# A change to a kernel

A Trainium2 kernel in Tile for eight cores. Each change is traced through the code before it is run; then its result is given, and at the end why.

## The inputs

From the reference program:

~~~python
D_MODEL = 1024
BATCH = 1
SEQ = 2048
DEPTH = 1
CHUNK = 64
N_HEADS_TOTAL = 16
HEAD_DIM = D_MODEL // N_HEADS_TOTAL
N_HEADS_A = 4
LEFT_CHUNKS = 8
BAND = (LEFT_CHUNKS + 1) * CHUNK
MAX_REL = 128
N_HEADS_B = 4
Q_BLOCK = 128
N_HEADS_C = 8
DECAY_LORA = D_MODEL // 16
AAA_LORA = D_MODEL // 16
GATE_LORA = D_MODEL // 8
WIDTH_A = N_HEADS_A * HEAD_DIM
WIDTH_B = N_HEADS_B * HEAD_DIM
WIDTH_C = N_HEADS_C * HEAD_DIM
MIX_WIDTH = WIDTH_A + WIDTH_B + WIDTH_C
COLS_A = 3 * WIDTH_A
COLS_B = 3 * WIDTH_B + N_HEADS_B
COLS_C = 3 * WIDTH_C + DECAY_LORA + AAA_LORA + GATE_LORA
IN_COLS = COLS_A + COLS_B + COLS_C
C_SPLITS = [int(s) for s in np.cumsum([WIDTH_C, WIDTH_C, WIDTH_C, DECAY_LORA, AAA_LORA])]
D_FF = ((8 * D_MODEL // 3 + 127) // 128) * 128
CONV_W = 3
RMS_EPS = 1e-6
LNX_EPS = 64e-5
NEG_INF = -1e30
kernel_name = "hybrid_chunked_fox_rwkv7_convglu"
_drawn_inputs = setup_float32
def setup_float32(seed: int = 0) -> dict:
    key = jax.random.key(0)
    ks = iter(jax.random.split(key, 32))
    nrm = lambda shape, s: jax.random.normal(next(ks), shape, jnp.float32) * s
    L = DEPTH
    return {
        "x": jax.random.normal(next(ks), (BATCH, SEQ, D_MODEL), jnp.float32),
        "mix_norm_g": 1.0 + nrm((L, D_MODEL), 0.02),
        "w_in": nrm((L, D_MODEL, IN_COLS), D_MODEL ** -0.5),
        "q_norm_a": 1.0 + nrm((L, HEAD_DIM), 0.02),
        "k_norm_a": 1.0 + nrm((L, HEAD_DIM), 0.02),
        "rel_bias": nrm((L, N_HEADS_A, 2 * MAX_REL + 1), 0.5),
        "q_norm_b": 1.0 + nrm((L, HEAD_DIM), 0.02),
        "k_norm_b": 1.0 + nrm((L, HEAD_DIM), 0.02),
        "forget_bias": 3.0 + nrm((L, N_HEADS_B), 0.5),
        "shift_mu": jax.random.uniform(next(ks), (L, COLS_C), jnp.float32),
        "w0": -2.0 + nrm((L, WIDTH_C), 0.5),
        "w2": nrm((L, DECAY_LORA, WIDTH_C), 0.5 * DECAY_LORA ** -0.5),
        "a0": nrm((L, WIDTH_C), 0.1),
        "a2": nrm((L, AAA_LORA, WIDTH_C), AAA_LORA ** -0.5),
        "g2": nrm((L, GATE_LORA, WIDTH_C), GATE_LORA ** -0.5),
        "k_k": 0.85 + nrm((L, N_HEADS_C, HEAD_DIM), 0.05),
        "k_a": 1.0 + nrm((L, N_HEADS_C, HEAD_DIM), 0.05),
        "r_k": nrm((L, N_HEADS_C, HEAD_DIM), 0.1),
        "lnx_g": 1.0 + nrm((L, WIDTH_C), 0.02),
        "lnx_b": nrm((L, WIDTH_C), 0.02),
        "w_out": nrm((L, MIX_WIDTH, D_MODEL), MIX_WIDTH ** -0.5),
        "ffn_norm_g": 1.0 + nrm((L, D_MODEL), 0.02),
        "w_up": nrm((L, D_MODEL, 2 * D_FF), D_MODEL ** -0.5),
        "conv_w": nrm((L, CONV_W, D_FF), CONV_W ** -0.5),
        "conv_b": nrm((L, D_FF), 0.02),
        "w_down": nrm((L, D_FF, D_MODEL), D_FF ** -0.5),
    }
def setup_float32(seed=0):
    import zlib
    import numpy as np
    out = dict(_drawn_inputs(seed))
    spreads = {}
    factors = {'mix_norm_g': 3.333,
     'q_norm_a': 8.0,
     'k_norm_a': 8.0,
     'rel_bias': 3.243,
     'q_norm_b': 8.0,
     'k_norm_b': 8.0,
     'w2': 2.832,
     'a0': 3.545,
     'k_k': 7.831,
     'lnx_g': 8.0,
     'lnx_b': 7.6,
     'ffn_norm_g': 3.843,
     'conv_b': 5.876}
    for name, (base, spread) in spreads.items():
        noise = np.random.default_rng([zlib.crc32(name.encode()), seed]).standard_normal(out[name].shape)
        drawn = base * np.exp(spread * noise) if base else spread * noise
        out[name] = __import__('jax').numpy.asarray(drawn.astype(out[name].dtype))
    for name, factor in factors.items():
        out[name] = (out[name] * factor).astype(out[name].dtype)
    return out
def setup_inputs():
    return {k: jnp.asarray(v).astype(jnp.bfloat16) for k, v in setup_float32(0).items()}
~~~

## The kernel

This version passes the check below. Parts that the changes do not touch are left out, as marked.

~~~python
from concourse import mybir
import concourse.bass as bass
from concourse.masks import make_identity
AF = mybir.ActivationFunctionType
OP = mybir.AluOpType
AX = mybir.AxisListType
bf = mybir.dt.bfloat16
f32 = mybir.dt.float32
NEG = -1e30
GROUPS = [list(range(8))]
EIGHT = ("core_a", "core_b", "hbm")
FOUR = ("core_a", "core_b")
def input_shard_spec():
    return {
# ... lines 15 to 20 left out
        "g2": (None, None, EIGHT),
# ... lines 22 to 27 left out
def kernel(tc, ins, outs):
    nc = tc.nc
    T = 2048
    DC = 1024
    pid = nc.partition_id()
    par = pid % 2
    hd = pid // 2
    def mm(out, l, r, start=True, stop=True):
        nc.tensor.matmul(out, l, r, start=start, stop=stop)
    x_d = ins["x"][0]
    w_in = ins["w_in"][0]
    mu_d = ins["shift_mu"][0]
    import contextlib
    est = contextlib.ExitStack()
    cst = est.enter_context(tc.sbuf_pool(name="cst", bufs=1))
    big = est.enter_context(tc.sbuf_pool(name="big", bufs=1))
    ps = est.enter_context(tc.psum_pool(name="ps", bufs=1))
    dr = est.enter_context(tc.tile_pool(name="dr", bufs=1, space=bass.MemoryType.DRAM))
    ACT = mybir.EngineType.Activation
    NOSYNC = mybir.DependencyInfo(mybir.DependencyClass.NoSync, mybir.DependencyReason.DATA)
    turn = [0]
    TAGB = {"r": 3, "s": 3, "o": 2}
    def pst(tag=None, dt=f32):
        if tag is None:
            tag = "rsorsors"[turn[0] % 8]
            turn[0] += 1
        return ps.tile([128, 512 if dt == f32 else 1024], dt, tag=tag, name="pst" + tag, bufs=TAGB[tag])
    def at(off, shape, dt, name, bufs=1):
        return big.tile(shape, dt, name=name, tag=name, offset=off, bufs=bufs)
    NF = 22
    FF = 2816
    R1, RO, R2, RD, RX = 0, 45056, 61440, 106496, 151552
    xT = at(0, [128, 8, T + 16], bf, "xT")
# ... lines 61 to 69 left out
    epsm = at(R2 + 24576, [128, T], bf, "epsm")
# ... lines 71 to 73 left out
    vrows2 = cst.tile([96, 128], bf, name="vrows2")
    grow = cst.tile([8, 128], bf, name="grow")
    lo, hi = slice(0, 64), slice(64, 128)
    def wload(eng, W, dst, width, src):
        eng.dma_start(out=W[:, :, dst:dst + width], in_=wv[:, :, src])
    def xload(h):
        for kt in range(8):
            nc.sync.dma_start(out=xT[:, kt, 16 + 1024 * h:16 + 1024 * h + 1024],
                              in_=x_d[1024 * h:1024 * h + 1024, 128 * kt:128 * kt + 128], transpose=True)
    CB = 1540
    v2 = lambda src: src.unsqueeze(0)
    SP = mybir.EngineType.SP
    with tc.manual_schedule(engines={SP}):
        xload(0)
        wload(nc.sync, Wk, 0, 64, bass.ds(hd * 64 + 256, 64))
        wload(nc.sync, Wk, 64, 64, bass.ds(hd * 64 + 768 + 256, 64))
        xload(1)
        wload(nc.sync, Wl, 0, 256, slice(CB + 1536, CB + 1792))
        wload(nc.sync, Wq, 0, 64, bass.ds(hd * 64, 64))
        wload(nc.sync, Wq, 64, 64, bass.ds(hd * 64 + 768, 64))
        nc.sync.dma_start(out=vrows2[0:8, :], in_=ins["ffn_norm_g"][0].rearrange("(k p) -> k p", p=128))
        nc.sync.dma_start(out=vrows2[8:74, :], in_=ins["conv_w"][0].rearrange("i (k p) -> (i k) p", p=128))
        nc.sync.dma_start(out=vrows2[74:96, :], in_=ins["conv_b"][0].rearrange("(k p) -> k p", p=128))
# ... lines 97 to 100 left out
    region = contextlib.ExitStack()
    region.enter_context(tc.manual_schedule(engines={ACT, DVE, PE}))
    pool_region = contextlib.ExitStack()
    pool_region.enter_context(tc.manual_schedule(engines={POOL}))
    nc.scalar.dma_start(out=grow[:], in_=ins["mix_norm_g"][0].rearrange("(k p) -> k p", p=128))
    for i, dst in ((0, 0), (1, 64)):
        wload(nc.scalar, Wrk, dst, 64, bass.ds(pid * 64 + (CB + 512 * i), 64))
    wload(nc.scalar, Wv, 0, 64, bass.ds(pid * 64 + (CB + 1024), 64))
    wload(nc.scalar, Wv, 64, 64, bass.ds(hd * 64 + 512, 64))
    wload(nc.scalar, Wv, 128, 64, bass.ds(hd * 64 + 768 + 512, 64))
    wload(nc.scalar, Wv, 192, 1, bass.ds(hd + 1536, 1))
    nc.scalar.preload_act_table_set("natural_log_exp_and_others")
    ident = cst.tile([128, 128], bf, name="ident")
    make_identity(nc, ident[:])
    for row, s_ in enumerate((mu_d[bass.ds(pid * 64, 64)], mu_d[bass.ds(pid * 64 + 512, 64)], ins["w0"][0], ins["a0"][0],
                              ins["k_k"][0, 0], ins["k_a"][0, 0], ins["r_k"][0, 0])):
        gd(out=vrows[row:row + 1, 0:64], in_=v2(s_))
    gd(out=vrows[7:9, :], in_=mu_d[1536:1792].rearrange("(k p) -> k p", p=128))
    for row, n_ in ((9, "k"), (10, "q")):
        gd(out=vrows[row:row + 1, 0:64], in_=v2(ins[n_ + "_norm_a"][0]))
        gd(out=vrows[row:row + 1, 64:128], in_=v2(ins[n_ + "_norm_b"][0]))
    w2s = cst.tile([128, 64], bf, name="w2s")
    gd(out=w2s[0:64, :], in_=ins["w2"][0])
    gd(out=w2s[64:128, :], in_=ins["a2"][0])
# ... lines 125 to 132 left out
    def level_masks(ns):
      for n in ns:
          m = cst.tile([128, 128], bf, name=f"lev{n}")
          h = n // 2
          nc.gpsimd.memset(m[:], 0.0)
          v = m[:].rearrange("p (a b) -> p a b", b=n)
          nc.gpsimd.memset(v[:, :, 0:h], 1.0)
          nc.gpsimd.affine_select(out=v, in_=v, compare_op=OP.is_ge, fill=0.0, base=-h, pattern=[[-n, 128 // n], [0, n]], channel_multiplier=1)
          nc.gpsimd.affine_select(out=v, in_=v, compare_op=OP.is_ge, fill=0.0, base=n - 1, pattern=[[n, 128 // n], [0, n]], channel_multiplier=-1)
          nc.gpsimd.tensor_tensor(m[:], m[:], ident[:], op=OP.add)
          lev[n] = m
    nc.vector.memset(xT[:, :, 0:16], 0.0)
# ... lines 145 to 155 left out
    vf = cst.tile([128, 115], f32, name="vf")
# ... lines 157 to 159 left out
    def fold(W, act=False):
        for kt in range(8):
            if act:
                nc.scalar.activation(W[:, kt, :], W[:, kt, :], AF.Copy, scale=vf[:, kt:kt + 1])
            else:
                nc.vector.tensor_scalar(W[:, kt, :], W[:, kt, :], vf[:, kt:kt + 1], None, op0=OP.mult)
# ... lines 166 to 179 left out
    ks = at(RX + 34688, [128, 1024], bf, "ks")
# ... lines 181 to 183 left out
    xres = cst.tile([128, 8, 258], bf, name="xres")
# ... lines 185 to 187 left out
    def shift(dst, src, mcol, n0, n1):
        nc.vector.tensor_scalar(dst[:, n0:n1], src[:, 1 + n0:1 + n1], vo[:, mcol - 8:mcol - 7], None, op0=OP.mult)
        nc.vector.scalar_tensor_tensor(dst[:, n0:n1], src[:, n0:n1], vf[:, mcol:mcol + 1], dst[:, n0:n1], op0=OP.mult, op1=OP.add)
    def evac_rk(tb, prk):
        c0 = 512 * tb
        rb = rinv[:, 1 + c0:513 + c0]
        hf, o = tb // 2, (tb % 2) * 512
        nc.vector.tensor_tensor(kr[64 * hf:64 * hf + 64, 1 + o:513 + o], prk[64:128, :], rb[64:128, :], op=OP.mult)
        nc.vector.tensor_tensor(rr[64 * hf:64 * hf + 64, 1 + o:513 + o], prk[0:64, :], rb[0:64, :], op=OP.mult)
        if tb == 1:
            nc.vector.tensor_copy(kr[64:128, 0:1], kr[0:64, 1024:1025])
            nc.vector.tensor_copy(rr[64:128, 0:1], rr[0:64, 1024:1025])
    def rinv_of(tb, pp):
        c0 = 512 * tb
        nc.scalar.activation(rinv[:, 1 + c0:513 + c0], pp[:], AF.Ln, scale=1.0 / 1024, bias=epsb[:, 1:2])
        nc.scalar.activation(rinv[:, 1 + c0:513 + c0], rinv[:, 1 + c0:513 + c0], AF.Exp, scale=-0.5)
    def epsm_of(tb, pp):
        nc.vector.tensor_scalar(epsm[:, 512 * tb:512 * tb + 512], pp[:], 1e-6 / 1024, 1e-12, op0=OP.mult, op1=OP.add)
    def rT_of(tb):
        c0 = 512 * tb
# ... lines 208 to 210 left out
        nc.vector.tensor_copy(rTs[tb][:], pr[:, 0:4])
    def values(tt):
        pv = pst("s")
        for kt in range(8):
            mm(pv[:, 0:193], xT[:, kt, 16 + 128 * tt:144 + 128 * tt], Wv[:, kt, :], start=(kt == 0), stop=(kt == 7))
        sc = rTs[tt // 4][:, tt % 4:tt % 4 + 1]
        nc.scalar.activation(vt[:, tt, :], pv[:, 0:64], AF.Copy, scale=sc)
        nc.scalar.activation(vAB[:, tt, :, 0:64], pv[:, 64:192].rearrange("p (a b) -> p a b", b=64), AF.Copy, scale=sc)
        nc.vector.tensor_scalar(fz[:, tt:tt + 1], pv[:, 192:193], sc, None, op0=OP.mult)
    def squares(h, dve):
        xq = at(R2, [128, 8, 1024], bf, "xq")
        for kt in range(8):
            xs = xT[:, kt, 16 + 1024 * h:1040 + 1024 * h]
# ... lines 224 to 228 left out
    def ss_mm(pp, xq, kt, i):
        mm(pp[:], ones[:], xq[:, kt, 512 * i:512 * i + 512], start=(kt == 0), stop=(kt == 7))
    def rk_mm(pp, kt, tb):
        mm(pp[:], Wrk[:, kt, :], xT[:, kt, 16 + 512 * tb:528 + 512 * tb], start=(kt == 0), stop=(kt == 7))
    def lora_mm():
        pw = [pst("s"), pst("s")]
        for i in range(2):
            proj(pw[i][:, 0:257], Wl, 128 * i, lambda kt: xT[:, kt, bass.ds(pid * 256 + 15, 257)])
        return pw
    def lora(pw):
        ro = rinv[:, bass.ds(pid * 256, 257)]
        for i in range(2):
            nc.vector.tensor_tensor(lown[:, i, :], pw[i][:, 0:257], ro, op=OP.mult)
            nc.vector.tensor_scalar(lsh[:, i, :], lown[:, i, 1:257], vo[:, 7 + i:8 + i], None, op0=OP.mult)
            nc.vector.scalar_tensor_tensor(lsh[:, i, :], lown[:, i, 0:256], vf[:, 15 + i:16 + i], lsh[:, i, :], op0=OP.mult, op1=OP.add)
# ... lines 244 to 249 left out
        with tc.collective(replica_groups=GROUPS, shared_outs=dst, sems=2) as cc:
            n_ = [cc.remote_dma_broadcast_einops(dst[i], lsh[:, i, :], remote_sem=cc.sems[i], repeat="R p c -> S p R c") for i in range(2)]
            for i in range(2):
                cc.wait_inc(cc.sems[i], n_[i], acquire=[dst[i]])
    ld = at(RD + 18432, [128, 8, 129], f32, "ld")
    av = at(RD + 22560, [128, 8, 128], bf, "av")
    def gates(q):
        pz = pst("r")
        pa_ = pst("r")
        for hf in range(2):
            cc0 = 1024 * hf + 512 * q
            mm(pz[64 * hf:64 * hf + 64, :], w2s[0:64, :], was[0:64, cc0:cc0 + 512])
# ... lines 262 to 270 stand in the diff
            eps_ap = eps_ap.rearrange("p i o t -> p i (o t)")
            mm(p2[:].rearrange("p (i t) -> p i t", t=128), blk[:], eps_ap, start=False, stop=True)
# ... lines 273 to 290 stand in the diff
        pq = pst("s")
        own = xT[:, :, 16:16 + T].rearrange("p k (i two t) -> p k i two t", two=2, t=128)
        for kt in range(8):
# ... lines 294 to 301 stand in the diff
    cl = at(RD + 26720, [128, 8, 129], f32, "cl")
    E5 = float(-0.6065306597126334)
    cm = cst.tile([128, 8], f32, name="cm")
    P = at(RD + 30848, [128, 8, 129], bf, "P")
    Pi = at(RD + 32928, [128, 8, 128], bf, "Pi")
    kq = at(RD + 34976, [128, 1024], bf, "kq")
    ksq = at(RD + 37024, [128, 1024], bf, "ksq")
    k2 = at(RD + 39072, [128, 1024], bf, "k2")
    AR = at(RD, [128, 8, 2, 128], bf, "AR")
    Bt = at(RD + 4096, [128, 8, 128], bf, "Bt")
    Kt = at(RD + 6144, [128, 8, 128], bf, "Kt")
    V = at(RD + 8192, [128, 16, 64], bf, "V")
# ... lines 314 to 319 left out
    def vmix(q):
        sl = slice(8 * q, 8 * q + 8)
        nc.gpsimd.tensor_tensor(vs1[:, sl, :], vt[:, sl, :], omr[:].unsqueeze(1).to_broadcast([128, 8, 64]), op=OP.mult)
        nc.gpsimd.tensor_tensor(vs2[:, sl, :], vt[:, sl, :], rows[:, 0:1, :].to_broadcast([128, 8, 64]), op=OP.mult)
    def vshift(q):
        vq = V[:, 8 * q:8 * q + 8, :]
        sl = slice(8 * q, 8 * q + 8)
        pv = pst("s")
        sl = slice(8 * q, 8 * q + 8)
        fl = lambda t_: t_.rearrange("p a b -> p (a b)")
        mm(pv[:], ident[:], fl(vs1[:, sl, :]), start=True, stop=False)
        mm(pv[:], shm[:], fl(vs2[:, sl, :]), start=False, stop=False)
        f0 = 64 if q == 0 else 0
        mm(pv[:, f0:], shb[:], fl(vs2[:, 8 * q - (q > 0):8 * q + 7, :]), start=False, stop=True)
        nc.scalar.activation(vq, pv[:].rearrange("p (a b) -> p a b", b=64), AF.Copy)
        m_ = vm[:, 8 * q:8 * q + 8]
        nc.vector.reduce_sum(m_, vq, axis=AX.X)
        nc.vector.tensor_scalar(m_, m_, 1.0 / 64, None, op0=OP.mult)
        nc.gpsimd.tensor_tensor(Vc[:, 8 * q:8 * q + 8, :], vq, m_.unsqueeze(2).to_broadcast([128, 8, 64]), op=OP.subtract)
    v4 = lambda t_, q: t_[:, 512 * q:512 * q + 512].rearrange("p (a b) -> p a b", b=128)
    def prep_decay(q):
        cs = slice(4 * q, 4 * q + 4)
        nc.vector.tensor_tensor_scan(cl[:, cs].rearrange("p a b -> p (a b)"), m0[:].rearrange("p a b -> p (a b)"),
                                     ld[:, cs].rearrange("p a b -> p (a b)"), 0.0, op0=OP.mult, op1=OP.add)
        nc.vector.tensor_copy(cm[:, cs], cl[:, cs, 64])
        nc.vector.tensor_tensor(cl[:, cs], cl[:, cs], cm[:, cs].unsqueeze(2).to_broadcast([128, 4, 129]), op=OP.subtract)
        nc.scalar.activation(P[:, cs], cl[:, cs], AF.Exp, scale=E5)
        nc.scalar.activation(Pi[:, cs], cl[:, cs, 1:129], AF.Exp, scale=-E5)
    def prep(q):
        cs = slice(4 * q, 4 * q + 4)
        f = slice(512 * q, 512 * q + 512)
        rn = rns[q]
        avf = av[:, cs].rearrange("p a b -> p (a b)")
        nc.gpsimd.tensor_scalar(k2[:, f], avf, vf[:, 13:14], vo[:, 5:6], op0=OP.mult, op1=OP.add)
        nc.gpsimd.tensor_tensor(k2[:, f], k2[:, f], ks[:, f], op=OP.mult)
        nc.vector.tensor_tensor(AR[:, cs, 1, :], v4(rs, q), P[:, cs, 1:129], op=OP.mult)
        nc.vector.scalar_tensor_tensor(kq[:, f], kq[:, f], float(2.0 ** 10), rn[:], op0=OP.mult, op1=OP.mult)
        nc.vector.tensor_tensor(ksq[:, f], kq[:, f], avf, op=OP.mult)
        nc.vector.tensor_tensor(Bt[:, cs], v4(ksq, q), Pi[:, cs], op=OP.mult)
        nc.vector.tensor_tensor(AR[:, cs, 0, :], v4(kq, q), P[:, cs, 0:128], op=OP.mult)
        nc.vector.tensor_tensor(Kt[:, cs], v4(k2, q), Pi[:, cs], op=OP.mult)
    def prep_late(q):
        cs = slice(4 * q, 4 * q + 4)
        f = slice(512 * q, 512 * q + 512)
        db = Dl[:, cs].unsqueeze(2).to_broadcast([128, 4, 128])
        nc.gpsimd.tensor_tensor(Bt2[:, cs], Bt[:, cs], db, op=OP.mult)
        nc.gpsimd.tensor_tensor(Kt2[:, cs], Kt[:, cs], db, op=OP.mult)
        nc.gpsimd.tensor_tensor(rk[:, f], rs[:, f], k2[:, f], op=OP.mult)
    nc.vector.memset(kA[64:128, :], -1.0)
    nc.vector.memset(kB[64:128, :], -1.0)
    pgv = pst("o", bf)
    nc.tensor.transpose(pgv[:, 0:8], grow[:], ident[0:8, 0:8])
    nc.vector.tensor_copy(vf[:, 0:8], pgv[:, 0:8])
# ... lines 373 to 383 left out
    pk = [None] * 4
# ... lines 385 to 387 left out
    epsm_of(1, ss[1])
    pgv = pst("s", bf)
    nc.vector.tensor_copy(vrows[0:7, 64:128], vrows[0:7, 0:64])
    nc.tensor.transpose(pgv[:, 0:11], vrows[:], ident[0:11, 0:11])
    nc.vector.tensor_copy(vf[:, 8:19], pgv[:, 0:11])
    nc.vector.tensor_scalar(vo[:, 0:9], vf[:, 8:17], -1.0, 1.0, op0=OP.mult, op1=OP.add)
    nc.vector.tensor_scalar(vf[:, 18:19], vf[:, 18:19], 0.125, None, op0=OP.mult)
    nc.vector.tensor_copy(rkv[0:64, 0:1], vf[0:64, 14:15])
    nc.vector.tensor_copy(rkv[64:128, 1:2], vf[64:128, 14:15])
    pk[0] = k_mm(0)
    evac_rk(0, prk[0])
    rT_of(0)
# ... lines 400 to 413 stand in the diff
    nc.gpsimd.memset(m0[:], 1.0)
    nc.gpsimd.memset(m0[:, :, 0:1], 0.0)
    nc.gpsimd.memset(Sp[:, 0, :], 0.0)
    nc.gpsimd.memset(qA[64:128, :], 0.0)
    nc.gpsimd.memset(qB[64:128, :], 0.0)
    nc.gpsimd.memset(qB[64:68, :], 1.0)
    nc.gpsimd.memset(qB[64:65, :], 0.0)
    gd(out=rows[:, 0, :], in_=mu_d[bass.ds(pid * 64 + 1024, 64)].partition_broadcast(128))
    gd(out=fb[:], in_=ins["forget_bias"][0].partition_broadcast(128))
    gd(out=rows[:, 1, :], in_=ins["lnx_g"][0].partition_broadcast(128))
    gd(out=rows[:, 2, :], in_=ins["lnx_b"][0].partition_broadcast(128))
    gd(out=g2s[:], in_=ins["g2"][0])
    gd(out=tabr[:, 511:768], in_=ins["rel_bias"][0])
# ... lines 427 to 442 left out
    nc.gpsimd.tensor_tensor(m2T[:], m2T[:], ident[:], op=OP.add)
# ... lines 444 to 447 left out
    level_masks((4, 8, 16))
# ... lines 449 to 455 left out
    nc.gpsimd.tensor_copy(maskB[:], cwide[:, bass.ds(par * (-128) + 128, 256)])
    nc.gpsimd.tensor_copy(fbf[:], fb[:])
    nc.gpsimd.tensor_scalar(omr[:], rows[:, 0, :], -1.0, 1.0, op0=OP.mult, op1=OP.add)
    nc.gpsimd.tensor_copy(tabr[:, 0:511], tabr[:, 511:512].to_broadcast([1, 511]))
# ... lines 460 to 471 left out
    share()
    prk = [pst("r"), pst("r")]
    for i in range(2):
        for kt in range(8):
            rk_mm(prk[i], kt, 2 + i)
    for i in range(2):
        c0 = 1024 + 512 * i
        for j in range(4):
            nc.sync.dma_start(out=rTs[2 + i][:, j:j + 1], in_=rinv[0:1, 1 + c0 + 128 * j:129 + c0 + 128 * j].unsqueeze(2))
    for i in range(2):
        evac_rk(2 + i, prk[i])
    for i in range(2):
# ... lines 484 to 495 stand in the diff
    rns = []
    for q in range(2):
        pn = pst("r")
        mm(pn[:], blk[:], ksq[:, 512 * q:512 * q + 512])
# ... lines 500 to 521 stand in the diff
    D = cst.tile([64, 16], f32, name="D")
    Bt2 = at(RD + 22656, [128, 8, 128], bf, "Bt2")
    Kt2 = at(RD + 24704, [128, 8, 128], bf, "Kt2")
    def scales():
        nc.vector.tensor_tensor(Dl[:, 0:7], cl[:, 0:7, 128], cm[:, 1:8], op=OP.add)
        nc.vector.memset(Dl[:, 7:8], 0.0)
        cmx = cst.tile([64, 1], f32, name="cmx")
        nc.vector.tensor_copy(cmx[:], cm[64:128, 0:1])
        nc.vector.tensor_tensor(Dl[0:64, 7:8], cl[0:64, 7, 128:129], cmx[:], op=OP.add)
        nc.scalar.activation(Dl[:], Dl[:], AF.Exp, scale=E5)
        nc.vector.tensor_copy(D[:, 0:8], Dl[0:64, :])
        nc.vector.tensor_copy(D[:, 8:16], Dl[64:128, :])
    Atok = at(RD + 12416, [128, 16, 2, 64], bf, "Atok")
# ... lines 535 to 544 left out
    dD = at(RX + 30592, [64, 16, 64], bf, "dD")
    Gc = at(RX + 32640, [64, 8, 64], bf, "Gc")
    Hc = at(RX + 33664, [64, 8, 64], bf, "Hc")
    b4 = lambda m_: m_[:].unsqueeze(1).to_broadcast([128, 4, 128])
    p4 = lambda p_: p_[:].rearrange("p (a b) -> p a b", b=128)
    qof = lambda grp: (grp % 2, grp // 2)
    def tok(q, k_):
# ... lines 552 to 554 left out
        for i in range(4):
            nc.tensor.transpose(pb[:, 128 * i:128 * i + 128], src(4 * q + i), ident[:])
# ... lines 557 to 559 left out
    def lm_mm(grp):
        cs = [4 * grp + i for i in range(4)]
        sl = slice(4 * grp, 4 * grp + 4)
        for j in cs:
            hs = slice(64 * (j // 8), 64 * (j // 8) + 64)
            c_ = j % 8
            pl = pst("r")
            ar = AR[hs, c_, :, :].rearrange("p a b -> p (a b)")
            mm(pl[:, 0:256], Bt[hs, c_, :], ar)
            mm(pl[:, 256:512], Kt[hs, c_, :], ar)
            lmj = LM[:, j].rearrange("p a b -> p (a b)")
            if j % 2 == 0:
                nc.vector.tensor_tensor(lmj, pl[:], lmask[:].rearrange("p a b -> p (a b)"), op=OP.mult)
            else:
                nc.scalar.activation(lmj[:, 0:256], pl[:, 0:256], AF.Copy, scale=-1.0)
                nc.scalar.activation(lmj[:, 256:512], pl[:, 256:512], AF.Copy)
                l4 = lmj.rearrange("p (a b t) -> p a b t", b=2, t=128)
                nc.gpsimd.affine_select(out=l4, in_=l4, compare_op=OP.is_ge, fill=0.0, base=-1, pattern=[[0, 2], [1, 2], [1, 128]], channel_multiplier=-1)
    def lm_fin(grp):
        cs = [4 * grp + i for i in range(4)]
        sl = slice(4 * grp, 4 * grp + 4)
        sel = nc.gpsimd.affine_select(out=LM[:, sl, 0, :], in_=LM[:, sl, 0, :], compare_op=OP.not_equal, fill=1.0, base=0, pattern=[[0, 4], [1, 128]],
                                channel_multiplier=-1)
        nc.vector.tensor_tensor(TT[:, sl], LM[:, sl, 0, :], b4(m2T), op=OP.mult)
        pb = pst("r", bf)
        for i, j in enumerate(cs):
            nc.tensor.transpose(pb[:, 128 * i:128 * i + 128], TT[:, j, :], ident[:])
        nc.scalar.activation(TN[:, sl].rearrange("p a b -> p (a b)"), pb[:, 0:512], AF.Copy)
        return sel
# ... lines 589 to 596 left out
    def level_u(n, grp, X, dve):
        sl = slice(4 * grp, 4 * grp + 4)
# ... lines 599 to 611 left out
    def mv(grp):
        cs = [4 * grp + i for i in range(4)]
        sl = slice(4 * grp, 4 * grp + 4)
# ... lines 615 to 618 left out
    def fin1(grp):
        cs = [4 * grp + i for i in range(4)]
        sl = slice(4 * grp, 4 * grp + 4)
# ... lines 622 to 625 left out
    def fin2(grp):
        cs = [4 * grp + i for i in range(4)]
        sl = slice(4 * grp, 4 * grp + 4)
# ... lines 629 to 639 left out
        nc.vector.tensor_tensor(f_(Gt[:, sl]), pg[0:64, 0:256], f_(dD[:, sl]), op=OP.add)
        nc.scalar.activation(f_(Hh[:, sl]), pg[0:64, 256:512], AF.Copy)
        nc.vector.tensor_tensor(Na[:, 2 * grp:2 * grp + 2], pN[0:64, 0:128].rearrange("p (a b) -> p a b", b=64),
                                dD[:, sl].rearrange("p (a two) b -> p a two b", two=2)[:, :, 0, :], op=OP.add)
    def pair(grp):
# ... lines 645 to 652 left out
        nc.vector.tensor_tensor(Hc[:, 2 * grp:2 * grp + 2], pc[0:64, 128:256].rearrange("p (a b) -> p a b", b=64),
                                Hh[:, 4 * grp:4 * grp + 4].rearrange("p (a two) b -> p a two b", two=2)[:, :, 1, :], op=OP.add)
    def fin3(grp):
        cs = [4 * grp + i for i in range(4)]
        sl = slice(4 * grp, 4 * grp + 4)
        hs = slice(64 * (grp // 2), 64 * (grp // 2) + 64)
# ... lines 659 to 666 left out
    def forget_a():
        nc.vector.tensor_scalar(fz[:], fz[:], fbf[:, 0:1], None, op0=OP.add)
        nc.vector.tensor_scalar(t1[:], fz[:], -1.0, None, op0=OP.mult)
        nc.vector.tensor_tensor(t1[:], t1[:], fz[:], op=OP.max)
        nc.vector.tensor_scalar(t2[:], fz[:], -1.0, 0.0, op0=OP.mult, op1=OP.max)
        nc.vector.memset(tot[:, 0:1], 0.0)
        nc.scalar.activation(t1[:], t1[:], AF.Exp, scale=-1.0)
        nc.scalar.activation(t1[:], t1[:], AF.Ln, bias=onef[:, 0:1])
    def forget_b():
        nc.vector.tensor_tensor(t1[:], t1[:], t2[:], op=OP.add)
        pc = pst("o")
        mm(pc[:, 0:16], triu[:], t1[:])
        mm(pc[:, 16:32], onef[:], t1[:])
        return pc
    def forget_c(pc):
        nc.vector.tensor_tensor_scan(tot[:, 1:17], onef[:, 0:16], pc[:, 16:32], 0.0, op0=OP.mult, op1=OP.add)
        nc.vector.tensor_tensor(t2[:], pc[:, 0:16], tot[:, 0:16], op=OP.add)
        nc.tensor.transpose(pc[0:16, 128:256], t2[:], identf[:])
    def forget_d(pc):
        nc.vector.tensor_copy(cr[:], pc[0:16, 128:256])
        for i in range(3):
            ch = cst.tile([16, 128], bf, name=f"ch{i}")
            nc.vector.tensor_copy(ch[:], cr[:])
            if i < 2:
                nc.vector.tensor_tensor(cr[:], cr[:], ch[:], op=OP.subtract)
            last_row = nc.gpsimd.dma_start(out=kB[65 + i:66 + i, :].rearrange("o (a b) -> o a b", b=128), in_=ch[:])
        return last_row
    bandr = cst.tile([128, 640], bf, name="bandr")
    e0 = ext[:]
    nc.gpsimd.dma_start(out=bandr[:], in_=bass.AP(e0.tensor, e0.offset, [[1, 128], [1, 640]]))
    band = cst.tile([128, 640], bf, name="band")
    biasA = cst.tile([128, 768], bf, name="biasA")
    def bias_a():
        nc.gpsimd.memset(biasA[:], NEG)
        for c0, c1 in ((0, 512), (512, 640)):
            pf = pst("s")
            mm(pf[:, 0:c1 - c0], flip[:], bandr[:, c0:c1])
            nc.scalar.activation(band[:, c0:c1], pf[:, 0:c1 - c0], AF.Copy)
# ... lines 705 to 780 stand in the diff
        for i in range(8):
            j = 8 * q + i
            mm(pg[:, 64 * i:64 * i + 64], gls[:, 128 * j:128 * j + 128], g2s[:])
        nc.scalar.activation(gt[:, 8 * q:8 * q + 8, :].rearrange("p a b -> p (a b)"), pg[:], AF.Copy)
    def bonus():
        pbn = pst("r")
        for c_ in range(8):
            mm(pbn[:, 2 * c_:2 * c_ + 2], rk[:, 128 * c_:128 * c_ + 128], rkv[:])
        nc.vector.tensor_copy(bon[:].rearrange("p (h c) -> p c h", h=2), pbn[:, 0:16].rearrange("p (c h) -> p c h", h=2))
        nc.gpsimd.tensor_tensor(GG[:], gt[:], r16(1), op=OP.mult)
        nc.gpsimd.tensor_tensor(BB[:], V[:], bon[:].unsqueeze(2).to_broadcast([128, 16, 64]), op=OP.mult)
        nc.gpsimd.tensor_tensor(BB[:], BB[:], r16(2), op=OP.add)
        nc.gpsimd.tensor_tensor(BB[:], BB[:], gt[:], op=OP.mult)
    def out_c(q, py):
        qs = slice(8 * q, 8 * q + 8)
# ... lines 796 to 800 left out
        b_ = yb[:, qs, :]
        nc.vector.tensor_tensor(b_, y_, s2[:, qs].unsqueeze(2).to_broadcast([128, 8, 64]), op=OP.mult)
        nc.vector.tensor_tensor(b_, b_, GG[:, qs, :], op=OP.mult)
        nc.vector.tensor_tensor(ypad[:, qs, bass.ds(par * 64, 64)], b_, BB[:, qs, :], op=OP.add)
        pb = pst("r", bf)
        for i in range(8):
            nc.tensor.transpose(pb[:, 128 * i:128 * i + 128], ypad[:, 8 * q + i, :], ident[:])
        nc.vector.tensor_copy(sendC[:, 4 * q:4 * q + 4, 2:258], pb[:].rearrange("p (a b) -> p a b", b=256))
    odd = lambda t_, q: t_[:, 8 * q:8 * q + 8, :].rearrange("p (a two) b -> p a two b", two=2)
# ... lines 810 to 831 left out
    def recurrence():
        order = (0, 1, 2, 3)
        steps = [(n, g_) for n in seq for g_ in order]
        Xn = level_x(*steps[0])
        for k_, (n, g_) in enumerate(steps):
            Xk = Xn
            if k_ + 1 < len(steps):
                Xn = level_x(*steps[k_ + 1])
            level_u(n, g_, Xk, k_ % 2 == 1)
# ... lines 841 to 847 left out
            if 15 <= k_ < 19:
                mv(order[k_ - 15])
            if n == 128:
                fin1(g_)
                if g_ > 0:
                    yield
                    fin2(g_ - 1)
                    yield
                if g_ > 1:
                    pair(g_ - 2)
# ... lines 858 to 875 left out
        state(4)
        yield
        finish(0)
        yield
        state(5)
        fin3(3)
        yield
        inner(1)
        state(6)
        yield
        outer(1)
        yield
# ... lines 888 to 893 stand in the diff
        mx = at(DO, [128, 4], f32, "mx", bufs=4)
        mb = at(DO + 128, [128, 1], bf, "mb", bufs=4)
        for b_ in range(nbank):
            bl = blocks[4 * b_:4 * b_ + 4]
            w_ = 128 * len(bl)
            pS = pst("s")
            ms = [x_ for x_ in range(len(bl)) if 4 * b_ + x_ >= m_from]
            mm(pS[:, 0:w_], q_t[:, 128 * i:128 * i + 128], k_t[:, 128 * bl[0]:128 * bl[0] + w_], start=True, stop=not ms)
            if ms:
                mo = (4 * b_ + ms[0] - m_from) * 128
                mm(pS[:, 128 * ms[0]:w_], ident[:], m_ap[:, mo:mo + w_ - 128 * ms[0]], start=False, stop=True)
            nc.vector.reduce_max(mb[:] if nbank == 1 else mx[:, b_:b_ + 1], pS[:, 0:w_], axis=AX.X)
            if b_ == nbank - 1 and nbank > 1:
                nc.vector.reduce_max(mb[:], mx[:, 0:nbank], axis=AX.X)
            yield mb
    def max_row(i, q_t, mb):
        po = pst("o")
        mm(po[0:1, 128:256], mb[:], ident[:])
        nc.vector.tensor_copy(q_t[64:65, 128 * i:128 * i + 128], po[0:1, 128:256])
        return po
    def pass2(po, i, q_t, k_t, v_t, blocks, m_ap, m_from, ycol):
# ... lines 915 to 917 left out
        def weigh(b_, bl, pT):
            for x_, kb in enumerate(bl):
                mm(po[:, 0:65], pT[:, 128 * x_:128 * x_ + 128], vAB[:, kb, v_t, :], start=(b_ == 0 and x_ == 0),
                   stop=(b_ == nbank - 1 and x_ == len(bl) - 1))
        for b_ in range(nbank):
            bl = blocks[4 * b_:4 * b_ + 4]
            w_ = 128 * len(bl)
            pS = pst("s")
            for x_, kb in enumerate(bl):
                o = pS[:, 128 * x_:128 * x_ + 128]
                g_ = 4 * b_ + x_
                mm(o, k_t[:, 128 * kb:128 * kb + 128], q_t[:, 128 * i:128 * i + 128], start=True, stop=g_ < m_from)
                if g_ >= m_from:
                    mm(o, m_ap[:, 128 * (g_ - m_from):128 * (g_ - m_from) + 128], ident[:], start=False, stop=True)
# ... lines 932 to 935 left out
            held = (b_, bl, pT)
# ... lines 937 to 943 left out
    for i in range(8):
        ab = list(range(max(0, 2 * i - 4), 2 * i + 2))
        mA = biasA[:, 128 * (6 - len(ab)):768]
        jobs.append(((i, qA, kA, ab, mA, 0), (i, qA, kA, 0, ab, mA, 0, 0)))
        ib = 7 - i
        bb = list(range(2 * ib + 2))
        jobs.append(((ib, qB, kB, bb, maskB, 2 * ib), (ib, qB, kB, 1, bb, maskB, 2 * ib, 64)))
    def attend():
        mbs, pos = {}, {}
        for t_ in range(18):
            a_ = pass1(*jobs[t_][0]) if t_ < 16 else iter(())
            c_ = pass2(pos[t_ - 2], *jobs[t_ - 2][1]) if t_ >= 2 else iter(())
            first = True
            go_a = go_c = True
            while go_a or go_c:
                r_ = next(a_, None)
                go_a = r_ is not None
                if go_a:
                    mbs[t_] = r_
                if first and 1 <= t_ < 17:
                    j_ = jobs[t_ - 1][0]
                    pos[t_ - 1] = max_row(j_[0], j_[1], mbs[t_ - 1])
# ... lines 966 to 974 stand in the diff
            d1 += 1
        else:
            next(g2, None)
            d2 += 1
    for g_ in (g1, g2):
        for _ in g_:
            pass
    pb = pst("s", bf)
    for i in range(8):
        nc.tensor.transpose(pb[:, 128 * i:128 * i + 128], yAB[:, i, :], ident[:])
    nc.vector.tensor_copy(sendAB[:, :, 2:130], pb[:].rearrange("p (a b) -> p a b", b=128))
    nc.vector.tensor_copy(sendAB[:, 1:8, 0:2], sendAB[:, 0:7, 128:130])
    region.close()
    il.close()
# ... lines 989 to 996 left out
    with tc.collective(replica_groups=GROUPS, shared_outs=[recvAB[:]], sems=1) as cc:
        (rv,) = cc.sems
        n_ = cc.remote_dma_broadcast_einops(recvAB[:], sendAB[:], remote_sem=rv, rearrange="R p S c -> S p R c")
        cc.wait_inc(rv, n_, acquire=[recvAB[:]])
    with tc.collective(replica_groups=GROUPS, shared_outs=[recvC[:]], sems=1) as cc:
        (rv,) = cc.sems
        n_ = cc.remote_dma_broadcast_einops(recvC[:], sendC[:], remote_sem=rv, rearrange="R p S c -> S p R c")
        cc.wait_inc(rv, n_, acquire=[recvC[:]])
    rAB = recvAB[:].rearrange("p (h two) c -> p h two c", two=2)
# ... lines 1006 to 1008 left out
    rC = recvC[:].rearrange("p (h two) c -> p h two c", two=2)
    nc.vector.tensor_tensor(mC[:], rC[:, :, 0, :], rC[:, :, 1, :], op=OP.add)
    wu.append(at(R2, [128, 8, 2, 1408], bf, "wu1"))
    prev = None
    dmas = []
    for s_ in range(2):
        for g_ in range(2):
            dmas.append(nc.sync.dma_start(out=wu[1][:, :, g_, 704 * s_:704 * s_ + 704],
                                          in_=wud[:, :, g_, 1408 + 704 * s_:1408 + 704 * s_ + 704]))
    wd = at(RD, [128, NF, 1024], bf, "wd")
    wdd = ins["w_down"][0].rearrange("(k p) c -> p k c", p=128)
    for s_ in range(2):
        dmas.append(nc.sync.dma_start(out=wd[:, 11 * s_:11 * s_ + 11, :], in_=wdd[:, 11 * s_:11 * s_ + 11, :]))
    for a_, b_ in zip(dmas[1:], dmas[:-1]):
        tc.add_manual_dep(a_.ins, b_.ins.name, NOSYNC, reason="load order")
    pos = [pst() for _ in range(8)]
    for c_ in range(8):
        for k_ in range(4):
            mm(pos[c_][:, 0:258], wo[:, k_, 128 * c_:128 * c_ + 128], mAB[:, k_, :], start=(k_ == 0), stop=False)
    for c_ in range(8):
        po = pos[c_]
        for k_ in range(4):
            mm(po[:, 0:258], wo[:, 4 + k_, 128 * c_:128 * c_ + 128], mC[:, k_, :], start=False, stop=(k_ == 3))
        nc.vector.tensor_tensor(x1[:, c_, :], po[:, 0:258], xres[:, c_, :], op=OP.add)
        nc.scalar.activation(h2[:, c_, :], x1[:, c_, :], AF.Copy, scale=vf[:, 19 + c_:20 + c_])
# ... lines 1034 to 1040 left out
    cw = lambda i, f_: vf[:, 27 + 22 * i + f_:28 + 22 * i + f_]
    for f_ in range(NF):
        w_ = wu[f_ // 11]
# ... lines 1044 to 1056 left out
        s_ = at(RX + 39168, [128, 256], bf, "s_", bufs=2)
        nc.scalar.activation(s_[:], c1[:], AF.Silu)
        vn = at(RX + 13376, [128, 256], f32, "vn", bufs=2)
        nc.vector.tensor_tensor(vn[:], pv[:, 0:256], r2[:, 2:258], op=OP.mult)
        nc.vector.tensor_tensor(act[:, f_, :], vn[:], s_[:], op=OP.mult)
    out = outs[0][0]
    ov = out.rearrange("(r t p) c -> p t r c", p=128, t=2)
    for tt in range(2):
        for ch in range(2):
            po = pst()
            for c_ in range(4):
                cc_ = 4 * ch + c_
                mm(po[:, 128 * c_:128 * c_ + 128], x1b[:, cc_, 2 + 128 * tt:130 + 128 * tt], ident[:], start=(c_ == 0), stop=False)
# ... lines 1070 to 1073 left out
            every = at(RO, [128, 8, 512], bf, "every", bufs=2)
# ... lines 1075 to 1080 left out
~~~

## The check

Each version is built for the chip and then run in the instruction-level simulator with its race detector on. The run must end, and the outputs must be finite and agree with the reference within bounds. A version can fail by a data race, a semaphore race, a deadlock, NaN or inf, wrong values, a read of memory that it has not written, or a refusal by the build. The simulator fills memory that was never written with NaN and refuses most reads of bytes that still belong to an earlier tile. Tile gives a tile its slot at its first write; tiles of one tag take their slots in the order in which the code first writes them, while other ready work may be reordered; a deadlock over slots is found when the kernel is built.

## Change 1, to the kernel above

~~~diff
--- before.py
+++ after.py
@@ -262,9 +262,11 @@
             mm(pa_[64 * hf:64 * hf + 64, :], w2s[64:128, :], was[64:128, cc0:cc0 + 512])
         nc.scalar.activation(ld[:, 4 * q:4 * q + 4, 1:129], pz[:].rearrange("p (a b) -> p a b", b=128), AF.Sigmoid, bias=vf[:, 10:11])
         nc.scalar.activation(av[:, 4 * q:4 * q + 4, :], pa_[:].rearrange("p (a b) -> p a b", b=128), AF.Sigmoid, bias=vf[:, 11:12])
-    def norm_ss(pp, eps_ap, tag):
+    def norm_sq(pp):
         sq = at(R2 + 36864, [128, 512], bf, "sq", bufs=2)
         nc.scalar.activation(sq[:], pp[:], AF.Square)
+        return sq
+    def norm_mm(sq, eps_ap, tag):
         p2 = pst(tag)
         mm(p2[:], blk[:], sq[:], start=True, stop=False)
         if len(eps_ap.shape) == 4:
@@ -273,18 +275,22 @@
         else:
             mm(p2[:], blk[:], eps_ap, start=False, stop=True)
         return p2
-    def norm_out(pp, p2, gcol, dstA, dstB):
+    def norm_fa(p2):
         fa = at(R2 + 32768, [128, 512], f32, "fa", bufs=2)
         nc.scalar.activation(fa[:], p2[:], AF.Ln, scale=1.0 / 64)
         nc.scalar.activation(fa[:], fa[:], AF.Exp, scale=-0.5)
+        return fa
+    def norm_out(pp, fa, gcol, dstA, dstB):
         nc.vector.scalar_tensor_tensor(dstA, pp[0:64, :], vf[0:64, gcol:gcol + 1], fa[0:64, :], op0=OP.mult, op1=OP.mult)
         nc.vector.scalar_tensor_tensor(dstB, pp[64:128, :], vf[64:128, gcol:gcol + 1], fa[64:128, :], op0=OP.mult, op1=OP.mult)
     def k_mm(tb, tag="r"):
         pk = pst(tag)
         proj(pk[:], Wk, 0, lambda kt: xT[:, kt, 16 + 512 * tb:528 + 512 * tb])
         return pk
-    def k_ss(tb, pk, tag):
-        return norm_ss(pk, epsm[:, 512 * tb:512 * tb + 512], tag)
+    def k_eps(tb):
+        return epsm[:, 512 * tb:512 * tb + 512]
+    def q_eps(j):
+        return epsm[:].rearrange("p (i two t) -> p i two t", two=2, t=128)[:, 4 * j:4 * j + 4, bass.ds(par, 1), :]
     def k_out(tb, pk, fa):
         norm_out(pk, fa, 17, kA[0:64, 512 * tb:512 * tb + 512], kB[0:64, 512 * tb:512 * tb + 512])
     def q_mm(j):
@@ -294,8 +300,6 @@
             mm(pq[:].rearrange("p (i t) -> p i t", t=128), Wq[:, kt, :],
                own[:, kt, 4 * j:4 * j + 4, bass.ds(par, 1), :].rearrange("p i o t -> p i (o t)"), start=(kt == 0), stop=(kt == 7))
         return pq
-    def q_ss(j, pq):
-        return norm_ss(pq, epsm[:].rearrange("p (i two t) -> p i two t", two=2, t=128)[:, 4 * j:4 * j + 4, bass.ds(par, 1), :], "o")
     def q_out(j, pq, fa):
         norm_out(pq, fa, 18, qA[0:64, 512 * j:512 * j + 512], qB[0:64, 512 * j:512 * j + 512])
     m0 = at(RD + 24640, [128, 4, 129], f32, "m0")
@@ -400,14 +404,14 @@
     pk[1] = k_mm(1)
     evac_rk(1, prk[1])
     rT_of(1)
-    fa0 = k_ss(0, pk[0], "r")
+    fa0 = norm_mm(norm_sq(pk[0]), k_eps(0), "r")
     xq = squares(1, (0, 2, 4, 6, 7))
     values(0)
     values(1)
-    fa1 = k_ss(1, pk[1], "r")
-    k_out(0, pk[0], fa0)
+    fa1 = norm_mm(norm_sq(pk[1]), k_eps(1), "r")
+    k_out(0, pk[0], norm_fa(fa0))
     values(2)
-    k_out(1, pk[1], fa1)
+    k_out(1, pk[1], norm_fa(fa1))
     values(3)
     nc.gpsimd.memset(ld[:, :, 0:1], 0.0)
     nc.gpsimd.memset(vAB[:, :, :, 64:65], 1.0)
@@ -484,12 +488,16 @@
         epsm_of(2 + i, ss[i])
     for tt in range(4, 7):
         values(tt)
+    pk[2] = k_mm(2, "o")
     for q in range(2):
+        f = slice(512 * q, 512 * q + 512)
         shift(ks, kr, 9, 512 * q, 512 * q + 512)
-        nc.vector.tensor_scalar(kq[:, 512 * q:512 * q + 512], ks[:, 512 * q:512 * q + 512], vf[:, 12:13], None, op0=OP.mult)
-        nc.vector.tensor_tensor(ksq[:, 512 * q:512 * q + 512], kq[:, 512 * q:512 * q + 512], kq[:, 512 * q:512 * q + 512], op=OP.mult)
+        nc.vector.tensor_scalar(kq[:, f], ks[:, f], vf[:, 12:13], None, op0=OP.mult)
+        nc.vector.tensor_tensor(ksq[:, f], kq[:, f], kq[:, f], op=OP.mult)
     values(7)
-    values(8)
+    sq2 = norm_sq(pk[2])
+    pk[3] = k_mm(3, "o")
+    sq3 = norm_sq(pk[3])
     vmix(0)
     gates(0)
     gates(1)
@@ -500,22 +508,25 @@
         rn = at(R2 + 20480, [128, 512], f32, "rn", bufs=2)
         nc.vector.tensor_scalar(rn[:], pn[:], 1e-24, float(2.0 ** 20), op0=OP.max, op1=OP.mult)
         rns.append(rn)
-    values(9)
+    values(8)
     for n0 in (0, 512):
         shift(rs, rr, 8, n0, n0 + 512)
+    values(9)
     back = nc.scalar.preload_act_table_set("natural_log_exp_and_others")
     for rn in rns:
         nc.scalar.activation(rn[:], rn[:], AF.Ln)
     for rn in rns:
         nc.scalar.activation(rn[:], rn[:], AF.Exp, scale=-0.5)
+    prep_decay(0)
     values(10)
     values(11)
-    prep_decay(0)
+    prep_decay(1)
+    p2 = norm_mm(sq2, k_eps(2), "r")
+    p3 = norm_mm(sq3, k_eps(3), "r")
+    fk2 = norm_fa(p2)
+    fk3 = norm_fa(p3)
     values(12)
     values(13)
-    prep_decay(1)
-    values(14)
-    values(15)
     vmix(1)
     pool_region.close()
     Dl = cst.tile([128, 8], f32, name="Dl")
@@ -705,76 +716,17 @@
         nc.gpsimd.memset(band[0:64, 576:640], NEG)
         nc.gpsimd.memset(band[64:128, 0:64], NEG)
         nc.gpsimd.tensor_copy(biasA[:, bass.ds(par * 128, 640)], band[:])
-    seq = (4, 8, 16, 32, 64, 128)
-    prep(0)
-    forget_a()
-    pk[2] = k_mm(2, "s")
-    prep(1)
-    lm_mm(0)
-    fpc = forget_b()
-    pk[3] = k_mm(3, "s")
-    scales()
-    fk = k_ss(2, pk[2], "o")
-    lm_mm(1)
-    forget_c(fpc)
-    lm_fin(0)
-    k_out(2, pk[2], fk)
-    rows_in = forget_d(fpc)
-    fk = k_ss(3, pk[3], "o")
-    lm_mm(2)
-    pq0 = q_mm(0)
-    lm_fin(1)
-    k_out(3, pk[3], fk)
-    fq = q_ss(0, pq0)
-    vshift(0)
-    lm_mm(3)
-    pq1 = q_mm(1)
-    lm_fin(2)
-    q_out(0, pq0, fq)
-    fq = q_ss(1, pq1)
-    vshift(1)
-    last = lm_fin(3)
-    q_out(1, pq1, fq)
-    bias_a()
-    pgv = pst("s", bf)
-    nc.tensor.transpose(pgv[:, 0:96], vrows2[:], ident[0:96, 0:96])
-    nc.vector.tensor_copy(vf[:, 19:115], pgv[:, 0:96])
-    il = contextlib.ExitStack()
-    il.enter_context(tc.issue_after(last.ins))
-    prep_late(0)
-    prep_late(1)
-    nc.gpsimd.tensor_tensor(dD[:], ident[0:64, 0:64].unsqueeze(1).to_broadcast([64, 16, 64]),
-                            D[:].unsqueeze(2).to_broadcast([64, 16, 64]), op=OP.mult)
-    level_masks((32, 64, 128))
-    nc.gpsimd.tensor_copy(xres[:], xT[:, :, bass.ds(pid * 256 + 14, 258)])
-    wo = at(RO, [128, 8, 1024], bf, "wo")
-    wod = ins["w_out"][0]
-    wl = []
-    wl.append(nc.sync.dma_start(out=wo[0:64, 0:4, :], in_=wod[0:256, :].rearrange("(h p) c -> p h c", p=64)))
-    wl.append(nc.sync.dma_start(out=wo[64:128, 0:4, :], in_=wod[256:512, :].rearrange("(h p) c -> p h c", p=64)))
-    wl.append(nc.sync.dma_start(out=wo[:, 4:8, :], in_=wod[512:1024, :].rearrange("(h p) c -> p h c", p=128)))
-    wud = ins["w_up"][0].rearrange("(k p) (g c) -> p k g c", p=128, g=2)
-    wu = [at(R1, [128, 8, 2, 1408], bf, "wu0")]
-    for s_ in range(2):
-        for g_ in range(2):
-            wl.append(nc.sync.dma_start(out=wu[0][:, :, g_, 704 * s_:704 * s_ + 704], in_=wud[:, :, g_, 704 * s_:704 * s_ + 704]))
-    tc.add_manual_dep(wl[0].ins, rows_in.ins.name, mybir.DependencyInfo(mybir.DependencyClass.Sync, mybir.DependencyReason.DATA), reason="small loads first")
-    for a_, b_ in zip(wl[1:], wl[:-1]):
-        tc.add_manual_dep(a_.ins, b_.ins.name, NOSYNC, reason="load order")
     GG = at(RD + 26752, [128, 16, 64], bf, "GG")
     BB = at(RD + 28800, [128, 16, 64], bf, "BB")
     gt = at(RD + 30848, [128, 16, 64], bf, "gt")
     ysq = at(RD + 32896, [128, 16, 64], bf, "ysq")
     yb = at(RD + 34944, [128, 16, 64], bf, "yb")
     ypad = at(RD + 36992, [128, 16, 128], bf, "ypad")
-    nc.gpsimd.memset(ypad[:], 0.0)
     s2 = cst.tile([128, 16], f32, name="s2")
     sendC = at(R2 + 28672, [128, 8, 258], bf, "sendC")
     sendAB = at(R2 + 32800, [128, 8, 130], bf, "sendAB")
     recvC = at(R2 + 34880, [128, 8, 258], bf, "recvC")
     recvAB = at(R2 + 39008, [128, 8, 130], bf, "recvAB")
-    nc.gpsimd.memset(sendC[:, 0, 0:2], 0.0)
-    nc.gpsimd.memset(sendAB[:, 0, 0:2], 0.0)
     r16 = lambda i_: rows[:, i_:i_ + 1, :].to_broadcast([128, 16, 64])
     def gate_mm(q):
         pg = pst("r")
@@ -888,6 +840,77 @@
         finish(1)
         nc.vector.tensor_copy(sendC[:, 1:8, 0:2], sendC[:, 0:7, 256:258])
         yield
+    seq = (4, 8, 16, 32, 64, 128)
+    prep(0)
+    values(14)
+    values(15)
+    prep(1)
+    lm_mm(0)
+    lm_mm(1)
+    pq0 = q_mm(0)
+    lm_fin(0)
+    forget_a()
+    k_out(2, pk[2], fk2)
+    lm_mm(2)
+    lm_fin(1)
+    scales()
+    pq1 = q_mm(1)
+    k_out(3, pk[3], fk3)
+    fpc = forget_b()
+    lm_mm(3)
+    lm_fin(2)
+    sq0 = norm_sq(pq0)
+    vshift(0)
+    forget_c(fpc)
+    sq1 = norm_sq(pq1)
+    last = lm_fin(3)
+    steps = recurrence()
+    next(steps)
+    p2 = norm_mm(sq0, q_eps(0), "o")
+    rows_in = forget_d(fpc)
+    fa0 = norm_fa(p2)
+    next(steps)
+    next(steps)
+    p2 = norm_mm(sq1, q_eps(1), "o")
+    q_out(0, pq0, fa0)
+    fa1 = norm_fa(p2)
+    next(steps)
+    next(steps)
+    vshift(1)
+    q_out(1, pq1, fa1)
+    next(steps)
+    next(steps)
+    bias_a()
+    pgv = pst("s", bf)
+    nc.tensor.transpose(pgv[:, 0:96], vrows2[:], ident[0:96, 0:96])
+    nc.vector.tensor_copy(vf[:, 19:115], pgv[:, 0:96])
+    next(steps)
+    next(steps)
+    il = contextlib.ExitStack()
+    il.enter_context(tc.issue_after(last.ins))
+    prep_late(0)
+    prep_late(1)
+    nc.gpsimd.tensor_tensor(dD[:], ident[0:64, 0:64].unsqueeze(1).to_broadcast([64, 16, 64]),
+                            D[:].unsqueeze(2).to_broadcast([64, 16, 64]), op=OP.mult)
+    level_masks((32, 64, 128))
+    nc.gpsimd.tensor_copy(xres[:], xT[:, :, bass.ds(pid * 256 + 14, 258)])
+    wo = at(RO, [128, 8, 1024], bf, "wo")
+    wod = ins["w_out"][0]
+    wl = []
+    wl.append(nc.sync.dma_start(out=wo[0:64, 0:4, :], in_=wod[0:256, :].rearrange("(h p) c -> p h c", p=64)))
+    wl.append(nc.sync.dma_start(out=wo[64:128, 0:4, :], in_=wod[256:512, :].rearrange("(h p) c -> p h c", p=64)))
+    wl.append(nc.sync.dma_start(out=wo[:, 4:8, :], in_=wod[512:1024, :].rearrange("(h p) c -> p h c", p=128)))
+    wud = ins["w_up"][0].rearrange("(k p) (g c) -> p k g c", p=128, g=2)
+    wu = [at(R1, [128, 8, 2, 1408], bf, "wu0")]
+    for s_ in range(2):
+        for g_ in range(2):
+            wl.append(nc.sync.dma_start(out=wu[0][:, :, g_, 704 * s_:704 * s_ + 704], in_=wud[:, :, g_, 704 * s_:704 * s_ + 704]))
+    tc.add_manual_dep(wl[0].ins, rows_in.ins.name, mybir.DependencyInfo(mybir.DependencyClass.Sync, mybir.DependencyReason.DATA), reason="small loads first")
+    for a_, b_ in zip(wl[1:], wl[:-1]):
+        tc.add_manual_dep(a_.ins, b_.ins.name, NOSYNC, reason="load order")
+    nc.gpsimd.memset(ypad[:], 0.0)
+    nc.gpsimd.memset(sendC[:, 0, 0:2], 0.0)
+    nc.gpsimd.memset(sendAB[:, 0, 0:2], 0.0)
     def pass1(i, q_t, k_t, blocks, m_ap, m_from):
         nb = len(blocks)
         nbank = (nb + 3) // 4
@@ -966,9 +989,9 @@
                 first = False
                 go_c = next(c_, 0) is None
                 yield
-    n1, n2 = 62, 60
+    n1, n2 = 53, 60
     d1 = d2 = 0
-    g1, g2 = recurrence(), attend()
+    g1, g2 = steps, attend()
     while d1 < n1 or d2 < n2:
         if d1 * n2 <= d2 * n1 and d1 < n1 or d2 >= n2:
             next(g1, None)
~~~

### Trace

1. Hunks in order.
   - `norm_ss` splits into `norm_sq` (tag `sq`, 2 buffers) and `norm_mm` (PSUM `tag`).
   - `norm_out` loses its Ln/Exp to `norm_fa` (tag `fa`, 2 buffers). `k_eps` and `q_eps` replace `k_ss` and `q_ss`.
   - The first two key blocks call the new pieces.
   - `pk[2]`, `pk[3]` move early, to PSUM tag `o`, with `sq2`, `sq3`; `values(8)` moves later.
   - `prep_decay(0)`, `prep_decay(1)`, `norm_mm` 2 and 3 and `norm_fa` are put among `values(8)` to `values(13)`. `values(14)` and `values(15)` leave the place before `vmix(1)`.
   - The driver block moves below `recurrence`, starts the generator `steps`, and takes nine `next(steps)` before the loads.
   - `n1` goes from 62 to 53, and `g1` becomes `steps`.

2. `sq` slots: 512 bf16 is 1024 bytes, two buffers, R2+36864 to R2+38912. The order of first writes is blocks 0, 1, `sq2`, `sq3`, `sq0`, `sq1`. Does `sq0` need a slot that is still read? Its slot is that of `sq2`, whose last reader is `norm_mm(sq2, k_eps(2), "r")`, written before `prep(0)`. `sq1` follows `norm_mm(sq3, ...)` likewise. Closed.

3. `fa` slots: 2048 bytes, two buffers, R2+32768 to R2+36864. `fk2` and `fk3` fill both until `k_out(2, pk[2], fk2)` and `k_out(3, pk[3], fk3)`. The next `norm_fa` comes after the first `next(steps)`, past both. For the last trip, `fa1 = norm_fa(p2)` takes the slot of `fk3`, already read. Closed by the two `k_out` lines.

4. PSUM `o` has two slots. `pk[2]` and `pk[3]` hold both from the `values(7)` area to their `k_out`. Is a third `o` tile written in between on the printed lines? `gates` and `pn` take `r`; `values` takes `s`; the two `norm_mm` take `r`. `fpc = forget_b()` takes `o` only after `k_out(3, ...)`, when both are free. Then `fpc` lives to `forget_d`, and `norm_mm(sq0, q_eps(0), "o")` takes the other slot. The second `norm_mm(..., "o")` follows `forget_d(fpc)`. No cycle on these lines; `level_x` is in lines left out.

5. PSUM `s` has three slots. `pq0` and `pq1` hold two until `q_out`. `vshift(0)`, after both, takes the third and releases it after its ACT copy. `vshift(1)` stands before `q_out(1)` and also fits the third. `values(14)` and `values(15)` use one each before `q_mm(0)`. What tags the recurrence takes is in lines left out.

6. Names. `steps` inside `recurrence` is local, so the outer `steps` does not collide. `f` in the `for q` loop is an outer slice, while `prep` and `prep_late` make their own. The `lev` entries: `level_masks((4, 8, 16))` precedes, and n = 32 starts at index 12 of `steps`. Nine yields at one per trip reach `level_x(*steps[9])`, n = 16, before `level_masks((32, 64, 128))`. The yields per trip sit in lines left out, so this stands only as far as that.

7. Loads and late Pool memsets. `rows_in` exists before `tc.add_manual_dep(wl[0].ins, rows_in.ins.name, ...)`. The `ypad` memset covers RD+36992 to RD+41088, over `ksq` and `k2`. `prep_late` has the last printed reads of `k2`, and it comes earlier in the code. `sendC` ends at R2+32800, 32 bytes into `fa`, and `sendAB` lies wholly inside the `fa` range; their memsets come after `q_out(1, pq1, fa1)`. Closed by that order.

8. The moved value tiles. `values(tt)` writes `nc.scalar.activation(vt[:, tt, :], pv[:, 0:64], AF.Copy, scale=sc)`. For the first trips tt = 0 to 3 come early; 4 to 7 stand around the `ks` loop; 8 and 9 around `shift(rs, ...)`; 10, 11, then 12, 13. After 13 the next line of the new file is `vmix(1)`, followed by `pool_region.close()`. `values(14)` and `values(15)` are written only after `prep(0)`, in the block below `recurrence`.

9. What does `vmix(1)` read? With q = 1, `sl = slice(8, 16)`. Its two Pool instructions read `vt[:, sl, :]`, partitions 0 to 127, token tiles 8 to 15. Tiles 8 to 13 have writers by then. Are 14 and 15 written by another line? No printed line besides `values` writes `vt`. In the version before, `values(14)` and `values(15)` stood directly above `vmix(1)`.

10. Could the schedule put the writes ahead of the read? Tile derives dependencies from the order of accesses in the code. The ACT write of `vt[:, 14, :]` comes after the Pool read, so it becomes a write-after-read: ACT waits for Pool. Thus the read is held before the write, not after. For `vmix(0)`, tiles 0 to 7 are all written by `values(7)`, so only the second half is hit.

11. What lies in those bytes? `vt[:, 14:16, :]` is 2 × 64 bf16 = 256 bytes per partition. They were never written by this tile: either NaN fill or bytes of an earlier occupant. `vs1` and `vs2` at 14 and 15 take them. Then `vshift(1)` multiplies all 512 columns by `ident[:]` and `shm[:]`, so a NaN in any of the rows would spread over its column of `V`. The value bytes are stale or unwritten on every schedule.

12. Weighing. The slot and tag changes close on printed lines, with hidden recurrence tags left over as a possible concern only. The `vmix(1)` read is certain on every schedule and comes before the recurrence, so it would be met first. The expected failure is a read of `vt` tiles 14 and 15 before any write; NaN further on would be its consequence.

Verdict before the run: it reads memory that it has not written, or goes out of bounds (chance of passing: 4 in 100).

### Result

The version read memory that it had not written, or went out of bounds.

~~~text
concourse.bass_interp.WorkerFailure: Worker process crashed during simulation: 6 (exit code 1), 7 (exit code 1), 8 (exit code 1)
Worker 6 raised RuntimeError: Attempt to read data for sbuf tensor vt_223 (id: 47) accessed memory that's partially uninitialized
(The other workers' errors are in this exception's `raised`, and on stderr.)
~~~

## Trying a fix

Steps 8 to 10 found this: `vt_223` in worker 6's message is `vt`, and "partially uninitialized" fits tiles 14 and 15 in the slice of `vmix(1)`. Both `values` calls must precede that read; their former place keeps `vmix(1)` inside the Pool region.

~~~diff
--- before.py
+++ after.py
@@ -528,4 +528,6 @@
     values(12)
     values(13)
+    values(14)
+    values(15)
     vmix(1)
     pool_region.close()
@@ -843,6 +845,4 @@
     seq = (4, 8, 16, 32, 64, 128)
     prep(0)
-    values(14)
-    values(15)
     prep(1)
     lm_mm(0)
~~~

All of `vt[:, 8:16, :]` is then written before `vmix(1)`, so its Pool reads wait for ACT. The two calls need only `s` banks, and `pk[2]` and `pk[3]` hold `o`, so no PSUM slot is short. The remaining risk is a fault hidden behind this one: nine `next(steps)` of `recurrence` now precede `prep_late`, and left-out lines may read `Bt2`, `Kt2` or `rk` there, or write over `epsm`. A pass is more likely than not. Chance of passing: 70 in 100.

The patched version passed the check.

The run confirms that, once `values(14)` and `values(15)` precede `vmix(1)`, no other fault stops the simulator; the patched version was not run on a chip. The patch cures the fault. It gives up one part of the change, the two calls between `prep(0)` and `prep(1)`. Moving `vmix(1)` below `values(15)` and above `vshift(1)` is another printed place. The forecast's doubts about `Bt2`, `Kt2`, `rk` and `epsm` rested on left-out lines.

## Why change 1 failed

Tile takes dependencies from the order of accesses in the code, so a read waits only for writes that stand before it. That rule comes from Tile's dependency tracking. Before the change, `values(14)` and `values(15)` stood directly above `vmix(1)`, and that order alone protected the read.

A chip would be harmed (not run): Pool would read whatever those bytes held, and `vshift(1)` would mix it into `V` for token tiles 14 and 15.

The trace in hindsight. Steps 8 to 10 decided it. Step 11 holds: a NaN spreads over its own column, and its "value bytes" are those of tiles 14 and 15, so 128 of the 512 columns are hit; the `shb` product, which it leaves out, carries tile 14 into the columns of tile 15 and no further. Steps 4, 5 and 6 rested on left-out recurrence lines; change 1 itself was built and failed only in the simulator, so their doubts about tags and level masks close at the build, and the patched version, which keeps those tags and the nine early `next(steps)`, passed. Step 7's order also held there.

To carry over. When a change moves some iterations of an unrolled producer later, check every consumer that reads any part of what the moved iterations write and was left in place, since Tile orders a read only after writes that precede it in the code.
